# Matmul order in the two-term EO product and the evacuation wait of the p1b product, in a fused RWKV-7 / sliding-window layer

A Trainium2 kernel in raw Bass, reviewed for correctness before it was run.

## The reference

~~~python
import functools
import jax, jax.numpy as jnp
from jax import lax
import numpy as np
D_MODEL = 1024
BATCH = 1
SEQ = 1024
DEPTH = 1
DEC_BATCH = 8
DEC_SEQ = 1
PAST_LEN = 8192
PAGE_SIZE = 128
MIX_WIDTH = D_MODEL
HEAD_DIM = 64
RWKV_WIDTH = MIX_WIDTH // 2
RWKV_HEADS = RWKV_WIDTH // HEAD_DIM
RWKV_DECAY_LORA = 64
RWKV_A_LORA = 64
RWKV_GATE_LORA = 128
RWKV_GN_EPS = 64e-5
SWA_WIDTH = MIX_WIDTH - RWKV_WIDTH
SWA_HEADS = SWA_WIDTH // HEAD_DIM
SWA_KV_HEADS = 2
SWA_GROUP = SWA_HEADS // SWA_KV_HEADS
WINDOW = 128
ROPE_THETA = 10000.0
ATTN_SCALE = HEAD_DIM ** -0.5
D_FF = 2816
CONV_WIDTH = 3
NORM_EPS = 1e-6
MASK_VALUE = -1e30
RWKV_SIZES = (RWKV_WIDTH, RWKV_WIDTH, RWKV_WIDTH, RWKV_DECAY_LORA, RWKV_A_LORA, RWKV_GATE_LORA)
RWKV_COLS = sum(RWKV_SIZES)
SWA_SIZES = (SWA_WIDTH, SWA_KV_HEADS * HEAD_DIM, SWA_KV_HEADS * HEAD_DIM)
PROJ_COLS = RWKV_COLS + sum(SWA_SIZES)
kernel_name = 'hymba_rwkv7_swa_sink_convffn_step'
def _offsets(sizes):
    return [int(s) for s in np.cumsum(sizes)[:-1]]
def _rmsnorm(x, g):
    xf = x.astype(jnp.float32)
    y = xf * lax.rsqrt(jnp.mean(xf * xf, axis=-1, keepdims=True) + NORM_EPS)
    return (y * g.astype(jnp.float32)).astype(x.dtype)
def _rope(x, pos):
    half = HEAD_DIM // 2
    inv = ROPE_THETA ** (-jnp.arange(half, dtype=jnp.float32) / half)
    ang = pos.astype(jnp.float32)[:, None] * inv[None, :]
    cos = jnp.cos(ang)[None, :, None, :]
    sin = jnp.sin(ang)[None, :, None, :]
    x1 = x[..., :half].astype(jnp.float32)
    x2 = x[..., half:].astype(jnp.float32)
    return jnp.concatenate([x1 * cos - x2 * sin, x2 * cos + x1 * sin], axis=-1).astype(x.dtype)
def _wkv_scan(r, w, k, v, kk, a, S0):
    def step(S, inp):
        r_t, w_t, k_t, v_t, kk_t, a_t = inp
        sa = jnp.einsum('bhvk,bhk->bhv', S, -kk_t)
        S = (S * w_t[:, :, None, :] + sa[..., None] * (kk_t * a_t)[:, :, None, :]
             + v_t[..., None] * k_t[:, :, None, :])
        return S, jnp.einsum('bhvk,bhk->bhv', S, r_t)
    xs = tuple(jnp.swapaxes(t, 0, 1) for t in (r, w, k, v, kk, a))
    S_T, o = lax.scan(step, S0, xs)
    return S_T, jnp.swapaxes(o, 0, 1)
def _rwkv7(p, prev_row, S0, P):
    B, T, _ = p.shape
    f32 = jnp.float32
    prev = jnp.concatenate([prev_row[:, None, :].astype(p.dtype), p[:, :-1]], axis=1)
    xm = p + (prev - p) * P['rwkv_mu']
    r, k, v, wd, ad, gd = jnp.split(xm, _offsets(RWKV_SIZES), axis=-1)
    w_log = -jax.nn.softplus(-(P['rwkv_w0'] + jnp.tanh(wd) @ P['rwkv_w_up']).astype(f32)) - 0.5
    decay = jnp.exp(-jnp.exp(w_log))
    a = jax.nn.sigmoid((P['rwkv_a0'] + ad @ P['rwkv_a_up']).astype(f32))
    g = (jax.nn.sigmoid(gd) @ P['rwkv_g_up']).astype(f32)
    heads = lambda t: t.reshape(B, T, RWKV_HEADS, HEAD_DIM)
    kf = k.astype(f32)
    kk = heads(kf * P['rwkv_k_k'].astype(f32))
    kk = kk / jnp.maximum(jnp.sqrt(jnp.sum(kk * kk, axis=-1, keepdims=True)), 1e-12)
    kf = heads(kf * (1.0 + (a - 1.0) * P['rwkv_k_a'].astype(f32)))
    rf, vf, a, decay = heads(r.astype(f32)), heads(v.astype(f32)), heads(a), heads(decay)
    S_T, o = _wkv_scan(rf, decay, kf, vf, kk, a, S0.astype(f32))
    mu = jnp.mean(o, axis=-1, keepdims=True)
    var = jnp.mean(jnp.square(o - mu), axis=-1, keepdims=True)
    o = ((o - mu) * lax.rsqrt(var + RWKV_GN_EPS)).reshape(B, T, RWKV_WIDTH)
    o = o * P['rwkv_ln_w'].astype(f32) + P['rwkv_ln_b'].astype(f32)
    bonus = (jnp.sum(rf * kf * P['rwkv_r_k'].astype(f32), axis=-1, keepdims=True) * vf).reshape(B, T, RWKV_WIDTH)
    out = ((o + bonus) * g).astype(p.dtype)
    return out, S_T.astype(S0.dtype), p[:, -1]
def _sink_attention(q, k, v, qpos, kpos, sinks):
    s = jnp.einsum('...qkgd,...skd->...kgqs', q, k, preferred_element_type=jnp.float32) * ATTN_SCALE
    diff = qpos[..., :, None] - kpos[..., None, :]
    valid = (diff >= 0) & (diff < WINDOW) & (kpos[..., None, :] >= 0)
    s = jnp.where(valid[..., None, None, :, :], s, MASK_VALUE)
    sink = sinks.astype(jnp.float32).reshape(SWA_KV_HEADS, SWA_GROUP)[:, :, None, None]
    m = jnp.maximum(jnp.max(s, axis=-1, keepdims=True), sink)
    e = jnp.exp(s - m)
    prob = e / (jnp.sum(e, axis=-1, keepdims=True) + jnp.exp(sink - m))
    return jnp.einsum('...kgqs,...skd->...qkgd', prob.astype(v.dtype), v)
def _swa_prompt(q, k, v, sinks):
    B, T, _, _ = q.shape
    nb = T // WINDOW
    qb = q.reshape(B, nb, WINDOW, SWA_KV_HEADS, SWA_GROUP, HEAD_DIM)
    kb = k.reshape(B, nb, WINDOW, SWA_KV_HEADS, HEAD_DIM)
    vb = v.reshape(B, nb, WINDOW, SWA_KV_HEADS, HEAD_DIM)
    pad = ((0, 0), (1, 0), (0, 0), (0, 0), (0, 0))
    kc = jnp.concatenate([jnp.pad(kb[:, :-1], pad), kb], axis=2)
    vc = jnp.concatenate([jnp.pad(vb[:, :-1], pad), vb], axis=2)
    qpos = jnp.arange(T, dtype=jnp.int32).reshape(nb, WINDOW)
    kpos = qpos[:, :1] - WINDOW + jnp.arange(2 * WINDOW, dtype=jnp.int32)[None, :]
    o = _sink_attention(qb, kc, vc, qpos, kpos, sinks)
    keep = min(WINDOW, T)
    return o.reshape(B, T, SWA_WIDTH), k[:, -keep:], v[:, -keep:]
def _swa_sample(q, k, v, sinks, cache_k, cache_v):
    B, T, _, _ = q.shape
    L = cache_k.shape[1]
    kc = jnp.concatenate([cache_k.astype(k.dtype), k], axis=1)
    vc = jnp.concatenate([cache_v.astype(v.dtype), v], axis=1)
    kpos = PAST_LEN - L + jnp.arange(L + T, dtype=jnp.int32)
    qpos = PAST_LEN + jnp.arange(T, dtype=jnp.int32)
    o = _sink_attention(q.reshape(B, T, SWA_KV_HEADS, SWA_GROUP, HEAD_DIM), kc, vc, qpos, kpos, sinks)
    return o.reshape(B, T, SWA_WIDTH), kc[:, -L:], vc[:, -L:]
def _conv_ffn(h, conv_prev, P):
    T = h.shape[1]
    u = h @ P['ffn_w_up']
    ext = jnp.concatenate([conv_prev.astype(u.dtype), u], axis=1)
    z = P['ffn_conv_b']
    for j in range(CONV_WIDTH):
        z = z + ext[:, j:j + T] * P['ffn_conv_w'][j]
    za, zb = jnp.split(z, 2, axis=-1)
    return (jax.nn.silu(za) * zb) @ P['ffn_w_down'], ext[:, T:]
def _layer(x, c, pos, wkv0, shift0, conv0, attend, P):
    B, T, _ = x.shape
    mod = jax.nn.silu(c) @ P['w_ada'] + P['b_ada']
    sh1, sc1, g1, sh2, sc2, g2 = jnp.split(mod[:, None, :], 6, axis=-1)
    h = _rmsnorm(x, P['norm_pre_mix']) * (1.0 + sc1) + sh1
    proj = h @ P['w_in']
    p_rwkv, q, k, v = jnp.split(proj, _offsets((RWKV_COLS,) + SWA_SIZES), axis=-1)
    y_rwkv, wkv_T, shift_T = _rwkv7(p_rwkv, shift0, wkv0, P)
    q = _rope(q.reshape(B, T, SWA_HEADS, HEAD_DIM), pos)
    k = _rope(k.reshape(B, T, SWA_KV_HEADS, HEAD_DIM), pos)
    v = v.reshape(B, T, SWA_KV_HEADS, HEAD_DIM)
    y_swa, kbuf, vbuf = attend(q, k, v, P['swa_sinks'])
    mix = jnp.concatenate([y_rwkv, y_swa], axis=-1) @ P['w_out']
    x = x + g1 * _rmsnorm(mix, P['norm_post_mix'])
    h2 = _rmsnorm(x, P['norm_pre_ffn']) * (1.0 + sc2) + sh2
    ff, conv_T = _conv_ffn(h2, conv0, P)
    x = x + g2 * _rmsnorm(ff, P['norm_post_ffn'])
    return x, (wkv_T, shift_T, kbuf, vbuf, conv_T)
def setup_inputs(seed: int = 0) -> dict:
    key = jax.random.key(seed)
    ks = iter(jax.random.split(key, 48))
    L = DEPTH
    win = min(WINDOW, PAST_LEN)
    def nrm(shape, scale=1.0):
        return jax.random.normal(next(ks), shape, jnp.float32) * scale
    def unif(shape, lo, hi):
        return jax.random.uniform(next(ks), shape, jnp.float32, lo, hi)
    return {
        'x_prompt': nrm((BATCH, SEQ, D_MODEL)),
        'x_sample': nrm((DEC_BATCH, DEC_SEQ, D_MODEL)),
        'state_rwkv_wkv': nrm((L, DEC_BATCH, RWKV_HEADS, HEAD_DIM, HEAD_DIM), 0.3),
        'state_rwkv_shift': nrm((L, DEC_BATCH, RWKV_COLS)),
        'cache_swa_k': nrm((L, DEC_BATCH, win, SWA_KV_HEADS, HEAD_DIM)),
        'cache_swa_v': nrm((L, DEC_BATCH, win, SWA_KV_HEADS, HEAD_DIM)),
        'state_ffn_conv': nrm((L, DEC_BATCH, CONV_WIDTH - 1, 2 * D_FF)),
        'c_prompt': nrm((BATCH, D_MODEL)),
        'c_sample': nrm((DEC_BATCH, D_MODEL)),
        'w_ada': nrm((L, D_MODEL, 6 * D_MODEL), 0.5 * D_MODEL ** -0.5),
        'b_ada': nrm((L, 6 * D_MODEL), 0.01),
        'norm_pre_mix': 1.0 + nrm((L, D_MODEL), 0.05),
        'norm_post_mix': 1.0 + nrm((L, D_MODEL), 0.05),
        'norm_pre_ffn': 1.0 + nrm((L, D_MODEL), 0.05),
        'norm_post_ffn': 1.0 + nrm((L, D_MODEL), 0.05),
        'w_in': nrm((L, D_MODEL, PROJ_COLS), D_MODEL ** -0.5),
        'rwkv_mu': unif((L, RWKV_COLS), 0.0, 1.0),
        'rwkv_w0': unif((L, RWKV_WIDTH), -5.0, -1.0),
        'rwkv_w_up': nrm((L, RWKV_DECAY_LORA, RWKV_WIDTH), RWKV_DECAY_LORA ** -0.5),
        'rwkv_a0': nrm((L, RWKV_WIDTH), 0.1),
        'rwkv_a_up': nrm((L, RWKV_A_LORA, RWKV_WIDTH), RWKV_A_LORA ** -0.5),
        'rwkv_g_up': nrm((L, RWKV_GATE_LORA, RWKV_WIDTH), RWKV_GATE_LORA ** -0.5),
        'rwkv_k_k': 0.85 + nrm((L, RWKV_WIDTH), 0.05),
        'rwkv_k_a': 1.0 + nrm((L, RWKV_WIDTH), 0.05),
        'rwkv_r_k': nrm((L, RWKV_HEADS, HEAD_DIM), 0.1),
        'rwkv_ln_w': 1.0 + nrm((L, RWKV_WIDTH), 0.05),
        'rwkv_ln_b': nrm((L, RWKV_WIDTH), 0.01),
        'swa_sinks': nrm((L, SWA_HEADS), 0.5),
        'w_out': nrm((L, MIX_WIDTH, D_MODEL), MIX_WIDTH ** -0.5),
        'ffn_w_up': nrm((L, D_MODEL, 2 * D_FF), D_MODEL ** -0.5),
        'ffn_conv_w': nrm((L, CONV_WIDTH, 2 * D_FF), CONV_WIDTH ** -0.5),
        'ffn_conv_b': nrm((L, 2 * D_FF), 0.01),
        'ffn_w_down': nrm((L, D_FF, D_MODEL), D_FF ** -0.5),
    }
def reference(x_prompt, x_sample, state_rwkv_wkv, state_rwkv_shift, cache_swa_k, cache_swa_v,
              state_ffn_conv, c_prompt, c_sample, w_ada, b_ada, norm_pre_mix, norm_post_mix,
              norm_pre_ffn, norm_post_ffn, w_in, rwkv_mu, rwkv_w0, rwkv_w_up, rwkv_a0, rwkv_a_up,
              rwkv_g_up, rwkv_k_k, rwkv_k_a, rwkv_r_k, rwkv_ln_w, rwkv_ln_b, swa_sinks, w_out,
              ffn_w_up, ffn_conv_w, ffn_conv_b, ffn_w_down):
    B, T = x_prompt.shape[0], x_prompt.shape[1]
    Td = x_sample.shape[1]
    dt = x_prompt.dtype
    pos_p = jnp.arange(T, dtype=jnp.int32)
    pos_s = PAST_LEN + jnp.arange(Td, dtype=jnp.int32)
    yp, ys = x_prompt, x_sample
    new_p, new_s = [], []
    for l in range(DEPTH):
        P = dict(w_ada=w_ada[l], b_ada=b_ada[l], norm_pre_mix=norm_pre_mix[l],
                 norm_post_mix=norm_post_mix[l], norm_pre_ffn=norm_pre_ffn[l],
                 norm_post_ffn=norm_post_ffn[l], w_in=w_in[l], rwkv_mu=rwkv_mu[l],
                 rwkv_w0=rwkv_w0[l], rwkv_w_up=rwkv_w_up[l], rwkv_a0=rwkv_a0[l],
                 rwkv_a_up=rwkv_a_up[l], rwkv_g_up=rwkv_g_up[l], rwkv_k_k=rwkv_k_k[l],
                 rwkv_k_a=rwkv_k_a[l], rwkv_r_k=rwkv_r_k[l], rwkv_ln_w=rwkv_ln_w[l],
                 rwkv_ln_b=rwkv_ln_b[l], swa_sinks=swa_sinks[l], w_out=w_out[l],
                 ffn_w_up=ffn_w_up[l], ffn_conv_w=ffn_conv_w[l], ffn_conv_b=ffn_conv_b[l],
                 ffn_w_down=ffn_w_down[l])
        yp, st_p = _layer(yp, c_prompt, pos_p,
                          jnp.zeros((B, RWKV_HEADS, HEAD_DIM, HEAD_DIM), dt),
                          jnp.zeros((B, RWKV_COLS), dt),
                          jnp.zeros((B, CONV_WIDTH - 1, 2 * D_FF), dt),
                          _swa_prompt, P)
        ys, st_s = _layer(ys, c_sample, pos_s, state_rwkv_wkv[l], state_rwkv_shift[l],
                          state_ffn_conv[l],
                          functools.partial(_swa_sample, cache_k=cache_swa_k[l], cache_v=cache_swa_v[l]),
                          P)
        new_p.append(st_p)
        new_s.append(st_s)
    wkv_p, shift_p, k_p, v_p, conv_p = [jnp.stack(a) for a in zip(*new_p)]
    wkv_s, shift_s, k_s, v_s, conv_s = [jnp.stack(a) for a in zip(*new_s)]
    return (yp, ys, wkv_p, shift_p, k_p, v_p, conv_p, wkv_s, shift_s, k_s, v_s, conv_s)
_drawn_inputs = setup_inputs
def setup_inputs(seed=0):
    import zlib
    import numpy as np
    out = dict(_drawn_inputs(seed))
    spreads = {}
    factors = {'norm_post_mix': 3.951,
     'norm_post_ffn': 3.874,
     'rwkv_ln_w': 4.051,
     'rwkv_ln_b': 27.116,
     'swa_sinks': 8.0,
     'ffn_conv_b': 8.0}
    for name, (base, spread) in spreads.items():
        noise = np.random.default_rng([zlib.crc32(name.encode()), seed]).standard_normal(out[name].shape)
        drawn = base * np.exp(spread * noise) if base else spread * noise
        out[name] = __import__('jax').numpy.asarray(drawn.astype(out[name].dtype))
    for name, factor in factors.items():
        out[name] = (out[name] * factor).astype(out[name].dtype)
    return out
~~~

## The kernel before

This version failed with a data race:

~~~text
PsumBankConflict: PSUM bank conflict (core 0): Activation READ(ps) and the earlier PE WRITE(ps) both use PSUM bank 0, partitions 0-31, and nothing orders them: the earlier instruction is PE instruction #2048 and engine Activation is only synchronized with PE instructions through #2035. Two engines may not access one 2048-byte PSUM bank within the same 32-partition quadrant at the same time, reads included and whether or not their bytes overlap (here partitions 0-63 on PE and 0-127 on Activation): the bank is one single-ported RAM per partition and the hardware does not arbitrate. On trn2 the NEFF runs to completion and NRT reports TRAINIUM_NC_ERROR_TYPE_PSUM_COLLISION (NRT_EXEC_COMPLETED_WITH_ERR, code 1004), a colliding read can return corrupted data and a colliding Activation or DVE write is mostly dropped; measured for every pairing of a PE write, an Activation read or write and a DVE read or write in one block, clean across quadrants and across banks. Order the two with a semaphore wait, or put them on different banks. (neuron-cc's scheduler fences such pairs, in a pass concourse does not run; Tile serializes the accesses to each PSUM bank.)
Prior Instruction I-2747 :  PE Matmult out=[dt.float32@ps_set+448:[[4096, 64], [1, 64]]] in=[dt.float32@cst_49_set:[[909, 64], [1, 64]], dt.float32@UNI_97_set+2432:[[7168, 64], [1, 64]]] start_tensor_calc=True stop_tensor_calc=True tile_size=(64, 64) tile_position=(0, 0) 
[cut]
~~~

Parts that the change does not touch are left out, as marked.

~~~python
from contextlib import ExitStack
import numpy as np
import concourse.bass as bass
from concourse import mybir
F32 = mybir.dt.float32
F32R = mybir.dt.float32r
U32 = mybir.dt.uint32
BF16 = mybir.dt.bfloat16
ALU = mybir.AluOpType
ACT = mybir.ActivationFunctionType
AX = mybir.AxisListType
P = 128
D = 1024
KD = D // P
T = 1024
NS = 8
N = T + NS
SL = N // 3
HD = 64
RW = 512
NJ = RW // P
RC = 14
PC = 20
FF = 2816
FC = FF // P
CW = 3
C = 64
NCH = T // C
NT = T // P
PW = N + 2
PO = 2
KAPPA = float(np.exp(np.float32(-0.5)))
NORM_EPS = 1e-6
GN_EPS = 64e-5
MASKED = -1e30
NORM_FLOOR = 1e-24
SCALE = HD ** -0.5
BLK = 16
D_STEPS = 4 + 2 * (BLK - 2) + 4
ORDER = (18, 14, 15, 16, 17, 19, 12, 13, 0, 4, 8, 1, 5, 9, 2, 6, 10, 3, 7, 11)
ROTATED = (18, 14, 15, 16, 17)
CONSTS = [("ident", P), ("pick9", 9), ("headsum", P), ("ones", P), ("beyond", C),
          ("after", C), ("upto", C), ("eye", C), ("half", 2), ("side", 2), ("window", 2 * P)]
PARAMS = [("b_ada", 48), ("norm_pre_mix", 8), ("norm_post_mix", 8), ("norm_pre_ffn", 8),
# ... lines 45 to 53 left out
CONST_AT, CONST_N = columns(CONSTS)
PARAM_AT, PARAM_N = columns(PARAMS)
def build_program(nc, io):
    ctx = ExitStack()
    with ctx:
# ... lines 59 to 70 left out
        def sem(name):
            return ctx.enter_context(nc.semaphore(name))
# ... lines 73 to 96 left out
        rope = PT[:, 10:12, PO:PW]
        (VJ, EB, VI, BN, KN, vTm, LT, MkT, DA, dtmp), at = place([
            ("VJ", [P, 2, NCH, C], F32), ("EB", [P, N + 64], F32), ("VI", [P, 2, NCH, C], F32), ("BN", [P, 2, NCH, C], F32),
            ("KN", [P, 2, NCH, C], F32), ("vTm", [P, NCH, C], F32), ("LT", [P, NCH, C], F32), ("MkT", [P, NCH, C], F32),
            ("DA", [P, BLK, BLK], F32), ("dtmp", [P, 64], F32)], REM)
        assert at <= RING - 3 * 4 * T
# ... lines 103 to 106 left out
        AFF_R, READS = (UNI[:, 0:2], UNI[:, 3:5]), (UNI[:, 1:3], UNI[:, 2:4])
        ST, ET = UNI[:, 5], UNI[:, 6]
        VJ, VI, BN, KN, vTm, LT, MkT, KB, Dm, DT, MP = (x[:] for x in (VJ, VI, BN, KN, vTm, LT, MkT, KB, Dm, DT, MP))
        bT, NbT = (BN[:, 0], BN[:, 1]), (BN[:, 1], BN[:, 0])
        kTm, NkT = (KN[:, 0], KN[:, 1]), (KN[:, 1], KN[:, 0])
        Bx, Beta = EB[:, 0:N], EB[:, 0:T].rearrange("p (u c) -> p u c", c=C)
        diagonals = VJ.rearrange("p n (z u) c -> p (n z) (u c)", z=2)
        MdA, MdB = (diagonals[:, x].rearrange("p (c y) -> p c y", y=32) for x in (0, 1))
        (F0, F1), FB = place([("F0", [P, N], F32), ("F1", [P, N], F32)], at)
# ... lines 116 to 138 left out
        x1_dram = nc.dram_tensor("x1_dram", [P, KD, N], F32).ap()
        scr_a = nc.dram_tensor("scr_a", [6, NS, RW], F32).ap()
        scr_o = nc.dram_tensor("scr_o", [NS, 8, 2, 32], F32).ap()
        def unit(f):
            return f[:, 0:T].rearrange("p (u c) -> p u c", c=C)
        ps = ctx.enter_context(nc.psum_tensor("ps", [P, 8, 512], F32))
# ... lines 145 to 174 left out
        S = {}
# ... lines 176 to 179 left out
        def by_parity(x):
            return x.rearrange("p (z u) c -> p z u c", z=2)
        def place_of(c):
            return 8 * (c // 8) + 4 * (c % 2) + c % 8 // 2
        def bank_of(c):
            return 2 * (c // 8) + c % 2
        HEADS = (slice(0, HD), slice(HD, P))
        SAMPLE_STEPS = 9
        PREP = ("decay", "rate", "norm", "kf", "rkk", "kk", "bonus", "scan", "exps", "alpha", "kappa", "beta",
                "ends")
        QUARTERS = ("p1a", "p2a", "Q", "EO", "AR")
        ONCE = ("values",)
# ... lines 192 to 231 left out
        SIGNALS = {
            "unit_mm": {"values": ["p_values"], "p1a": ["p1a_mm"], "p1b": ["p1b_mm"], "p0": ["p0_mm"], "p2a": ["p2a_mm"],
                        "p2b": ["p2b_mm"], "W1": ["W1_mm"], "X": ["X_mm"], "J1": ["J1_mm"], "J2": ["J2_mm"], "J3": ["J3_mm"],
                        "Q": ["Q_mm"], "EO": ["EO_mm"], "AR": ["AR_mm"]},
# ... lines 236 to 246 left out
        COUNTS, HOME = {}, {}
# ... lines 248 to 263 left out
        JOBS = 2 * FC + KD * (FC // 2)
        block = ctx.enter_context(nc.Block())
        ADA_A, ADA_B = 16, 32
        @block.sync
        def _(sp):
# ... lines 269 to 271 left out
            for n in range(4):
                dma(raw[:, n], io["ada"][n], raw_in[n])
            for i, (dst, src) in enumerate([(cst, "consts"), (low16, "low16"), (par, "params"), (shift_st, "shift_st"),
                                            (lora, "lora"), (g_up, "g_up")]):
                dma(dst[:], io[src], consts_in)
# ... lines 277 to 354 left out
            def tile(src, slot, count):
                if count is not None:
                    sp.wait_ge(s("w3_lo"), count)
                dma(raw3[:, slot], src, s(f"raw3_in{slot}"))
            for m, c in enumerate((0, FC, 1, FC + 1)):
                if m == 3:
                    for k in range(KD):
# ... lines 362 to 366 left out
            with sp.Fori(1, FC // 2) as i:
                for x, (name, off) in enumerate((("up", 0), ("down", -2), ("down", -1), ("up", FC), ("up", 1),
                                                 ("up", FC + 1))):
                    tile(one(io[name], i * 2 + off), (1 + x) % 3, i * 6 + (x - 4))
# ... lines 371 to 384 left out
        XG = [PT[:, 12, PO:PW], PT[:, 18, PO:PW], dif[:, 0], dif[:, 1]]
        POOL_FROM = 5
        @block.tensor
        def _(pe):
            def ada_tile(n, bank, loads):
                pe.wait_ge(raw_in[n % 4], loads * 16)
                for x in range(2):
                    k = n % 4 * 2 + x
                    strip = slice(32 * (k % 4), 32 * (k % 4) + 32)
                    mm = nc.tensor.matmul(ps[strip, bank, :], cTs[:, k, :], raw[:, n % 4, x * 512:(x + 1) * 512],
                                          start=(k < 4), stop=(k >= 4))
                mm.then_inc(ada_used, 1)
            def ada_turn(g, bank, at):
                pe.wait_ge(s("ada_row"), g + 1)
                for i in range(4):
                    mm = nc.tensor.matmul(ps[:, bank, at + i * 9:at + i * 9 + 9], ada_row[:, i * P:(i + 1) * P],
                                          const("pick9"), start=True, stop=True)
                mm.then_inc(s("ada_turned"), 1)
            def product(bank_set, w, x, x_ready=None, order=range(KD)):
                for k in order:
                    if x_ready is not None:
                        pe.wait_ge(*x_ready(k))
                    for n, (a, b) in enumerate(((0, 0), (0, 1), (1, 0))):
                        for t in range(3):
                            mm = nc.tensor.matmul(ps[:, 3 * bank_set + t, 0:SL], w[:, a, k * P:(k + 1) * P],
                                                  x[:, k, b, t * SL:(t + 1) * SL],
                                                  start=(k == order[0] and n == 0), stop=(k == order[-1] and n == 2))
                return mm
            pe.wait_ge(silu_c, 1)
            for g in range(ADA_A // 4):
                for x in range(4):
                    ada_tile(4 * g + x, 6 + g % 2, g + 1)
                if g == 1:
                    pe.wait_ge(consts_in, 16 * 6)
                    pe.wait_ge(sq_used, KD)
                    for t in range(3):
                        mm = nc.tensor.matmul(ps[:, 3 + t, 0:SL], ones, sqA_sum[:, t * SL:(t + 1) * SL], start=True,
                                              stop=True)
                    mm.then_inc(sumsq_ready, 1)
# ... lines 424 to 432 left out
            for n in range(2):
                for i in range(4):
                    mm = nc.tensor.transpose(ps[:, 6 + n, i * P:(i + 1) * P],
                                             PT[:, 19, PO + (4 * n + i) * P:PO + (4 * n + i + 1) * P], ident)
                mm.then_inc(s("v_turns"), 1)
            pe.wait_ge(proj_out, PC)
            pe.wait_ge(s("v_turned"), 2)
            for i, c in enumerate((18, 19)):
                mm = nc.tensor.transpose(ps[0:NS, 6, i * P:(i + 1) * P], PT[:, c, PO + T:PW], ident)
            mm.then_inc(s("kvrow_turned"), 1)
            def scores(i):
# ... lines 444 to 446 left out
                for j in range(4):
                    for kv in range(2):
                        h = slice(HD * kv, HD * kv + HD)
                        mm = nc.tensor.matmul(ps[:, 2 * kv + j // 2, (j % 2) * 2 * P + lo:(j % 2 + 1) * 2 * P],
                                              PT[h, 14 + j, PO + i * P:PO + (i + 1) * P],
                                              PT[h, 18, PO + (i - 1) * P + lo:PO + (i + 1) * P], start=True, stop=True)
                        if j == 3:
                            mm.then_inc(s("scored"), 1)
            def turn_probs(u):
# ... lines 456 to 459 left out
                for j in range(4):
                    for kt in range(2):
                        if i == 0 and kt == 0:
                            continue
                        mm = nc.tensor.transpose(ps[:, 4 + j // 2, ((j % 2) * 2 + kt) * P:((j % 2) * 2 + kt + 1) * P],
                                                 S4[:, u % 4, j, kt * P:(kt + 1) * P], ident)
                mm.then_inc(s("probs_turns"), 1)
            def values(i):
# ... lines 468 to 473 left out
                for j in range(4):
                    for kt in kts:
                        for kv in range(2):
                            mm = nc.tensor.matmul(ps[HD * kv:HD * kv + HD, 6, j * P:(j + 1) * P],
                                                  VA[:, i - 1 + kt, HD * kv:HD * kv + HD], PR[:, kv, j, kt, :],
                                                  start=(kt == kts[0]), stop=(kt == 1))
# ... lines 480 to 496 left out
            def sample_attention(n):
                if n == 0:
                    pe.wait_ge(s("cache_in"), 32)
                    pe.wait_ge(s("masked"), 2 * NT)
                    for b in range(NS):
                        mm = nc.tensor.transpose(ps[:, b // 4, (b % 4) * P:(b % 4 + 1) * P], Kf[:, b, :], ident)
                    mm.then_inc(s("sk_turns"), 1)
                elif n == 1:
                    pe.wait_ge(s("sk_turned"), 1)
                    for b in range(NS):
                        for kv in range(2):
                            h = slice(HD * kv, HD * kv + HD)
                            mm = nc.tensor.matmul(ps[:, 2 + kv, b * 4:b * 4 + 4], KTs[h, b, :],
                                                  PT[h, 14:18, PO + T + b], start=True, stop=True)
                    mm.then_inc(s("s_scored"), 1)
                elif n == 2:
                    pe.wait_ge(s("s_copied"), 1)
                    nc.tensor.transpose(ps[0:64, 0, 0:P], sS[:], ident).then_inc(s("s_turns"), 1)
                elif n == 3:
                    pe.wait_ge(s("s_probs"), 1)
                    nc.tensor.transpose(ps[:, 2, 0:64], sP[:], ident[0:64, 0:64]).then_inc(s("s_turns"), 1)
                elif n == 4:
                    pe.wait_ge(s("s_turned"), 1)
                    for b in range(NS):
                        for kv in range(2):
                            mm = nc.tensor.matmul(ps[HD * kv:HD * kv + HD, 1, b * 4:b * 4 + 4],
                                                  Vf[:, b, HD * kv:HD * kv + HD], sPT[:, b * 8 + kv * 4:b * 8 + kv * 4 + 4],
                                                  start=True, stop=True)
                    mm.then_inc(s("s_valued"), 1)
                    pe.wait_ge(s("s_mixed"), 1)
            def by_head_sum(bank, src):
                for t in range(3):
                    mm = nc.tensor.matmul(ps[:, bank + t, 0:SL], bones, src[:, t * SL:(t + 1) * SL],
                                          start=True, stop=True)
                return mm
            def at_place(x):
                return lambda h, c: x[h, place_of(c)]
            def piece_of(piece, j, x):
                half = x // 2 if piece in QUARTERS else x
                first = x % 2 == 0 or piece not in QUARTERS
                par, n = j % 2, half_count(j, half)
                chunks = range(4 * x, 4 * x + 4) if piece in QUARTERS else range(8 * x, 8 * x + 8)
                def unit_product(side, stationary, moving, crossed):
                    for c in chunks:
                        for g in range(2):
                            m = moving(HEADS[g], c)
                            w = m.shape[1] * (m.shape[2] if len(m.shape) == 3 else 1)
                            at = 256 * side + c % 8 // 2 * w
                            mm = nc.tensor.matmul(ps[HEADS[g ^ (crossed and c % 2)], bank_of(c), at:at + w],
                                                  stationary(HEADS[g], c), m, start=True, stop=True)
                    if tells(piece, x):
                        mm.then_inc(signal(piece + "_mm"), 1)
                if piece == "decay":
# ... lines 550 to 554 left out
                    for t in range(3):
                        mm = nc.tensor.matmul(ps[:, 4 + t, 0:SL], lora[0:64, j * P:(j + 1) * P],
                                              PT[0:64, 12, PO + t * SL:PO + (t + 1) * SL], start=True, stop=True)
                    mm.then_inc(signal("p_decay"), 1)
                elif piece == "rate":
                    pe.wait_ge(*nth("sig_decay", j + 1))
                    for t in range(3):
                        mm = nc.tensor.matmul(ps[:, 4 + t, 0:SL], lora[64:P, j * P:(j + 1) * P],
                                              PT[64:P, 12, PO + t * SL:PO + (t + 1) * SL], start=True, stop=True)
                    mm.then_inc(signal("p_rate"), 1)
# ... lines 565 to 572 left out
                elif piece == "values":
                    pe.wait_ge(*nth("bonus", j + 1))
                    for c in chunks:
                        for g in range(2):
                            mm = nc.tensor.matmul(ps[HEADS[g ^ c % 2], 4 + c % 2, c // 2 * C:c // 2 * C + C],
                                                  PT[HEADS[g], 8 + j, PO + c * C:PO + (c + 1) * C], ident[HEADS[g], HEADS[g]],
                                                  start=True, stop=True)
                    if tells(piece, x):
                        mm.then_inc(signal("p_values"), 1)
                elif piece == "turn_sample":
                    pe.wait_ge(*nth("v_tokens", NJ))
                    pe.wait_ge(s("smp_ready"), NJ)
                    pe.wait_ge(*nth("exps", NJ))
                    for x in range(NJ):
                        mm = nc.tensor.transpose(ps[0:48, 6, x * P:(x + 1) * P], SMP[:, x].rearrange("p q b -> p (q b)"),
                                                 ident)
                    mm.then_inc(s("smp_turns"), 1)
                elif piece == "p1a":
                    if first:
                        pe.wait_ge(*nth("alpha", j + 1))
                        pe.wait_ge(*nth("beta", j + 1))
                        pe.wait_ge(*nth("ends_ready", j + 1))
                        if j >= 1:
                            pe.wait_ge(*nth("ar_out", n - 2))
                        else:
                            pe.wait_ge(s("s_mixed"), 1)
                    unit_product(0, lambda h, c: Beta[h, c], lambda h, c: READS[par][h, :, c], 1)
                elif piece == "p1b":
                    pe.wait_ge(s("aff"), j + 1)
                    pe.wait_ge(*nth("low_out", n))
                    pe.wait_ge(*nth("nbt_out", n))
                    unit_product(0, lambda h, c: Beta[h, c], lambda h, c: Aff[par][h, c], 1)
                elif piece == "p0":
                    unit_product(1, lambda h, c: Alpha[h, c], lambda h, c: ident[h, h], 1)
                elif piece == "p2a":
                    if first:
                        pe.wait_ge(*nth("kappa", j + 1))
                        pe.wait_ge(*nth("bt_out", n))
                        pe.wait_ge(*nth("at_out", n))
                    unit_product(0, lambda h, c: KB[h, c], lambda h, c: READS[par][h, :, c], 1)
                elif piece == "p2b":
                    pe.wait_ge(*nth("nkt_out", n))
                    unit_product(0, lambda h, c: KB[h, c], lambda h, c: Aff[par][h, c], 1)
                elif piece == "W1":
                    pe.wait_ge(*nth("kt_out", n))
                    pe.wait_ge(*nth("v_tokens", j + 1))
                    unit_product(1, at_place(MkT), at_place(vTm), 0)
                elif piece == "X":
                    pe.wait_ge(*nth("w1_out", n))
                    pe.wait_ge(*nth("d_ready", j + 1))
                    unit_product(0, at_place(LT), at_place(Dm), 0)
                elif piece == "J1":
                    pe.wait_ge(*nth("dt_ready", j + 1))
                    pe.wait_ge(*nth("x_out", n))
                    unit_product(1, at_place(MP), at_place(DT), 0)
                elif piece == "J2":
                    pe.wait_ge(*nth("j1_out", n))
                    unit_product(0, at_place(MP), at_place(LT), 0)
                elif piece == "J3":
                    pe.wait_ge(*nth("j2_out", n))
                    unit_product(1, at_place(MP), at_place(MkT), 0)
                elif piece == "Q":
                    if first:
                        pe.wait_ge(*nth("j3_out", n))
                    unit_product(0, at_place(LT), lambda h, c: VI[h, :, place_of(c)], 0)
                elif piece == "EO":
                    if first:
                        pe.wait_ge(*nth("q_out", n))
                    for term, (stat, mov) in enumerate(((VJ[:, 1], BN), (vTm, KN))):
                        for c in chunks:
                            for g in range(2):
                                mm = nc.tensor.matmul(ps[HEADS[g ^ c % 2], bank_of(c), c % 8 // 2 * P:c % 8 // 2 * P + P],
                                                      stat[HEADS[g], place_of(c)], mov[HEADS[g], :, place_of(c)],
                                                      start=(term == 0), stop=(term == 1))
                    if tells(piece, x):
                        mm.then_inc(signal("EO_mm"), 1)
                elif piece == "AR":
                    if first:
                        pe.wait_ge(*nth("o_part", n))
                    unit_product(0, at_place(VJ[:, 0]), lambda h, c: BN[h, :, place_of(c)], 1)
            def chain(j, c):
                if c == 0:
                    pe.wait_ge(*nth("e_out", 2 * j + 2))
                    if j >= 1:
                        pe.wait_ge(s("o_done"), 2 * j)
                elif c == 1:
                    pe.wait_ge(*nth("ar_out", 2 * j + 2))
                pe.wait_ge(s("state_ready"), NCH * j + c)
                for h in HEADS:
                    mm = nc.tensor.matmul(ps[h, 7, 0:C], ET[h, place_of(c)], ident[h, h], start=True, stop=(c == 0))
                if c >= 1:
                    for h in HEADS:
                        mm = nc.tensor.matmul(ps[h, 7, 0:C], Aff[j % 2][h, c], ST[h, c - 1], start=False, stop=True)
                mm.then_inc(s("state_mm"), 1)
            def outer(j, half):
                if half == 0:
                    pe.wait_ge(s("state_ready"), NCH * (j + 1))
                else:
                    pe.wait_ge(s("o_done"), 2 * j + 1)
                for c in range(max(1, 8 * half), 8 * half + 8):
                    for h in HEADS:
                        mm = nc.tensor.matmul(ps[h, 7, c % 8 * C:c % 8 * C + C], ST[h, c - 1], R[j % 2][h, c],
                                              start=True, stop=True)
                mm.then_inc(s("outer_mm"), 1)
            for j in range(-1, NJ + 1):
                for piece, x in order(j):
                    if piece == "sample":
                        sample_attention(x)
                    elif piece == "chain":
                        chain(j - 1, x)
                    elif piece == "outer":
                        outer(j - 1, x)
                    else:
                        piece_of(piece, j + 1 if piece in PREP else j, x)
            pe.wait_ge(s("or_in"), 16)
            for j in range(NJ):
                mm = nc.tensor.transpose(ps[:, 5, j * NS:(j + 1) * NS], OR[:, j * P:(j + 1) * P], ident[0:NS, 0:NS])
            mm.then_inc(s("or_turns"), 1)
            pe.wait_ge(s("o_sample"), 1)
            pe.wait_ge(s("o_done"), 2 * NJ)
            pe.wait_ge(s("sig_g"), 1)
            def gn_gate(j, bank):
                for t in range(3):
                    mm = nc.tensor.matmul(ps[:, bank + t, 0:SL], g_up[:, j * P:(j + 1) * P],
                                          PT[:, 13, PO + t * SL:PO + (t + 1) * SL], start=True, stop=True)
                mm.then_inc(s("gn_gate"), 1)
            def gn_mean(j, bank):
                by_head_sum(bank, PT[:, 8 + j, PO:PW]).then_inc(s("gn_mean"), 1)
            def gn_var(j, bank):
                pe.wait_ge(s("gn_square"), j + 1)
                by_head_sum(bank, XG[j]).then_inc(s("gn_var"), 1)
            gn_mean(0, 0)
            gn_mean(1, 3)
            pe.wait_ge(s("centred"), 1)
            gn_var(0, 0)
            pe.wait_ge(s("centred"), 2)
            gn_mean(2, 3)
            pe.wait_ge(s("gn_log"), 1)
            gn_var(1, 0)
# ... lines 712 to 735 left out
            def total_of_squares(bank_set, most, added, last, count):
                pe.wait_ge(s("sq_added"), added)
                for src, start in ((most, True), (last, False)):
                    if not start:
                        pe.wait_ge(s("sq_c"), count)
                    for t in range(3):
                        mm = nc.tensor.matmul(ps[:, 3 * bank_set + t, 0:SL], ones, src[:, t * SL:(t + 1) * SL],
                                              start=start, stop=not start)
                mm.then_inc(s("sq_total"), 1)
            pe.wait_ge(s("out_out"), KD)
            total_of_squares(0, sqs, KD - 1, sq2[:, (KD - 1) % 2], KD)
            for k in range(KD):
                pe.wait_ge(s("sq_c"), KD + k + 1)
                for t in range(3):
                    mm = nc.tensor.matmul(ps[:, 3 + t, 0:SL], ones, sq2[:, k % 2, t * SL:(t + 1) * SL],
                                          start=(k == 0), stop=(k == KD - 1))
                mm.then_inc(s("sq_summed"), 1)
# ... lines 753 to 758 left out
            def down(i, w3):
                pe.wait_ge(s("w3_lo"), w3)
                pe.wait_ge(s("g_lo"), i * 2)
                for k in range(KD):
# ... lines 763 to 770 left out
                    for f in range(2):
                        w = spl3[:, (first + f) % 3]
                        for n, (a, b) in enumerate(((0, 0), (0, 1), (1, 0))):
                            for t in range(3):
                                mm = nc.tensor.matmul(ps[:, 3 * (down_set(i, y)) + t, 0:SL], w[:, a, k * P:(k + 1) * P],
                                                      act2[:, f, b, t * SL:(t + 1) * SL],
                                                      start=(f == 0 and n == 0), stop=(f == 1 and n == 2))
                    mm.then_inc(s("ffn_mm"), 1)
            LAST = FC // 2
# ... lines 780 to 803 left out
        def _(act):
# ... lines 805 to 904 left out
                elif n == 2:
                    act.wait_ge(s("s_maxed"), 1)
                    nc.scalar.activation(sP[:], sP[:], ACT.Exp, bias=nm[0:64, 0, 0:1], accum_out=den[0:64, 0, 0:1])
                    nc.scalar.activation(sk[0:64, 0, 0:1], sk[0:64, 0, 0:1], ACT.Exp).then_inc(s("s_exped"), 1)
                elif n == 3:
                    act.wait_ge(s("s_turns"), 2)
                    nc.scalar.activation(sPT[:], ps[:, 2, 0:64], ACT.Copy).then_inc(s("s_turned"), 1)
                elif n == 4:
                    act.wait_ge(s("s_valued"), 1)
                    nc.scalar.activation(PT[:, 14:18, PO + T:PW], ps[:, 1, 0:32].rearrange("p (b j) -> p j b", j=4),
                                         ACT.Copy).then_inc(s("s_mixed"), 1)
            def piece_of(piece, j, x):
                half = x // 2 if piece in QUARTERS else x
                par, n = j % 2, half_count(j, half)
                u = slice(8 * half, 8 * half + 8)
                side = const("side")
                if piece == "decay":
                    act.wait_ge(*nth("p_decay", j + 1))
                    if j >= 1:
                        act.wait_ge(*nth("exps", j))
                    nc.scalar.activation(slices(F0[:]), ps[:, 4:7, 0:SL], ACT.Sigmoid, bias=param("rwkv_w0", j)
                                         ).then_inc(signal("sig_decay"), 1)
                elif piece == "rate":
                    act.wait_ge(*nth("p_rate", j + 1))
                    if j >= 1:
                        act.wait_ge(*nth("beta", j))
                        act.wait_ge(*nth("alpha", j))
                        act.wait_ge(s("smp_ready"), j)
                    else:
                        act.wait_ge(s("kvp_out"), 16)
                        act.wait_ge(s("sc_ready"), 1)
                    nc.scalar.activation(slices(F1[:]), ps[:, 4:7, 0:SL], ACT.Sigmoid, bias=param("rwkv_a0", j)
                                         ).then_inc(signal("sig_rate"), 1)
                    nc.scalar.activation(F3, PT[:, 4 + j, PO:PW], ACT.Square, scale=param("rwkv_k_k", j)
                                         ).then_inc(signal("k_square"), 1)
                    act.wait_ge(*nth("sig_rate", j + 1))
                    nc.scalar.activation(F4, F1[:], ACT.Identity, bias=sc_mod[:, j:j + 1], scale=param("rwkv_k_a", j)
                                         ).then_inc(signal("k_rate"), 1)
                elif piece == "norm":
                    act.wait_ge(*nth("p_norm", j + 1))
                    nc.scalar.activation(slices(F3), ps[:, 4:7, 0:SL], ACT.Relu, bias=eps[:, 3:4]).then_inc(signal("k_floor"), 1)
                    act.wait_ge(*nth("k_floor", j + 1))
                    inverse_root(F3, F3, eps[:, 2:3], 1.0).then_inc(signal("k_norm"), 1)
                elif piece == "exps":
                    act.wait_ge(*nth("scan", j + 1))
                    act.wait_ge(*nth("p_bonus", j + 1))
                    if j >= 2:
                        act.wait_ge(s("outer_mm"), 2 * j - 2)
                    nc.scalar.activation(R[par].rearrange("p u c -> p (u c)"), F0[:, 0:T], ACT.Exp, scale=-KAPPA)
                    nc.scalar.activation(Bx[:, 0:T], F0[:, 0:T], ACT.Exp, scale=KAPPA)
                    nc.scalar.activation(SMP[:, j, 1, :], F0[:, T:N], ACT.Exp, scale=-KAPPA).then_inc(signal("exps"), 1)
                elif piece == "values":
                    act.wait_ge(*nth("p_values", j + 1))
                    if j >= 1:
                        act.wait_ge(*nth("EO_mm", 2 * j))
                    nc.scalar.activation(vTm.rearrange("p (e z u) c -> p z e (u c)", e=2, z=2),
                                         ps[:, 4:6, :].rearrange("p z (e x) -> p z e x", e=2), ACT.Copy).then_inc(signal("v_tokens"), 1)
                elif piece == "turn_sample":
                    act.wait_ge(s("smp_turns"), 1)
                    nc.scalar.activation(SM48, ps[0:48, 6, :], ACT.Copy).then_inc(s("sm48_ready"), 1)
                elif piece == "low":
                    act.wait_ge(*nth("p1a_mm", n))
                    nc.scalar.activation(MdA[:, u], two_wide(half)[:, :, 1 - par, 0:32], ACT.Identity, scale=side[:, 0:1]
                                         ).then_inc(signal("diag_out"), 1)
                elif piece == "p1b":
                    act.wait_ge(*nth("p1b_mm", n))
                    nc.scalar.activation(by_parity(bT[par][:, u]), narrow(half, 0), ACT.Copy).then_inc(signal("bt_out"), 1)
                elif piece == "p0":
                    act.wait_ge(*nth("p0_mm", n))
                    nc.scalar.activation(by_parity(VI[:, 0, u]), narrow(half, 1), ACT.Copy).then_inc(signal("at_out"), 1)
                elif piece == "p2b":
                    act.wait_ge(*nth("p2b_mm", n))
                    nc.scalar.activation(by_parity(kTm[par][:, u]), narrow(half, 0), ACT.Copy
                                         ).then_inc(signal("kt_out"), 1)
                elif piece == "W1":
                    act.wait_ge(*nth("W1_mm", n))
                    nc.scalar.activation(by_parity(VI[:, 1, u]), narrow(half, 1), ACT.Copy
                                         ).then_inc(signal("w1_out"), 1)
                elif piece == "spread":
                    for dst, src, turned, told in ((Dm, MdA, "d_turned", "d_ready"), (DT, MdB, "dt_turned", "dt_ready")):
                        act.wait_ge(*nth(turned, j + 1))
                        nc.scalar.activation(dst[:, :, 0:32], src, ACT.Identity, scale=side[:, 0:1])
                        nc.scalar.activation(dst[:, :, 32:C], src, ACT.Identity, scale=side[:, 1:2]
                                             ).then_inc(signal(told), 1)
                elif piece == "X":
                    act.wait_ge(*nth("X_mm", n))
                    nc.scalar.activation(by_parity(MP[:, u]), narrow(half, 0), ACT.Copy).then_inc(signal("x_out"), 1)
                elif piece == "Q":
                    act.wait_ge(*nth("Q_mm", n))
                    nc.scalar.activation(VJ[:, :, u].rearrange("p x u c -> p u x c"), two_wide(half), ACT.Copy
                                         ).then_inc(signal("q_out"), 1)
                elif piece == "EO":
                    act.wait_ge(*nth("EO_mm", n))
                    if j >= 1:
                        act.wait_ge(s("state_mm"), NCH * j)
                    out = two_wide(half)
                    nc.scalar.activation(ET[:, u], out[:, :, par], ACT.Copy).then_inc(signal("e_out"), 1)
                    o = PT[:, 8 + j, PO + half * 512:PO + half * 512 + 512].rearrange("p (u z c) -> p z u c", z=2, c=C)
                    nc.scalar.activation(o, by_parity(out[:, :, 1 - par]), ACT.Copy).then_inc(signal("o_part"), 1)
            for j in range(-1, NJ + 1):
                for piece, x in order(j):
                    if piece == "sample":
                        sample_attention(x)
                    elif piece not in ("chain", "outer", "solve") and tells(piece, x):
                        piece_of(piece, j + 1 if piece in PREP else j, x)
            act.wait_ge(s("or_turns"), 1)
            nc.scalar.activation(PT[:, 8:12, PO + T:PW], ps[:, 5, 0:4 * NS].rearrange("p (j b) -> p j b", b=NS),
                                 ACT.Copy).then_inc(s("o_sample"), 1)
            def gn_square(j):
                act.wait_ge(s("centred"), j + 1)
                nc.scalar.activation(XG[j], PT[:, j, PO:PW], ACT.Square).then_inc(s("gn_square"), 1)
            def gn_log(j):
                act.wait_ge(s("gn_var"), j + 1)
                nc.scalar.activation(slices(XG[j]), ps[:, 0:3, 0:SL], ACT.Ln, bias=eps[:, 1:2], scale=1.0 / HD
                                     ).then_inc(s("gn_log"), 1)
            def gn_std(j):
                act.wait_ge(s("gn_log"), j + 1)
                nc.scalar.activation(XG[j], XG[j], ACT.Exp, scale=-0.5).then_inc(s("gn_std"), 1)
            def mix_hi(k, row, signal):
                nc.scalar.activation(XS[:, k, 0], PT[:, row, PO:PW], ACT.Copy).then_inc(s(signal), 1)
            def whi_out(n):
                act.wait_ge(raw_in[n % 4], ((ADA_A + ADA_B + PC + n) // 4 + 1) * 16)
                whi(n % 2, n % 4)
            gn_square(0)
            act.wait_ge(s("wkvs_out"), 16)
            gn_square(1)
            gn_log(0)
            act.wait_ge(s("states_out"), 16 * NJ)
            act.wait_ge(s("o_done"), 2 * NJ)
            mix_hi(4, 14, "mix_hi_a")
            gn_square(2)
# ... lines 1036 to 1195 left out
        def _(dve):
# ... lines 1197 to 1344 left out
            def piece_of(piece, j, x):
# ... lines 1346 to 1359 left out
                elif piece == "rkk":
# ... lines 1361 to 1363 left out
                    else:
                        dve.wait_ge(*nth("p1b_mm", 2 * j))
                    nc.vector.scalar_tensor_tensor(Bx, r, param("rwkv_r_k", j), F4, ALU.mult, ALU.mult
                                                   ).then_inc(signal("rkk"), 1)
# ... lines 1368 to 1503 left out
            def normalised(j):
                Y = PT[:, j, PO:PW]
# ... lines 1506 to 1509 left out
            def gated(j, bank_set):
                Y = PT[:, j, PO:PW]
# ... lines 1512 to 1705 left out
def host_arrays(v):
# ... lines 1707 to 1724 left out
    for name, width in PARAMS:
        if name == "sinks":
            p = np.broadcast_to(v["swa_sinks"][0][None, :], (P, 8))
        elif name == "sink_rows":
            p = np.tile(v["swa_sinks"][0], 16)[:, None]
# ... lines 1730 to 1746 left out
OUTPUTS = [("o_y", [P, KD, N]), ("o_shift", [P, RC, NS + 1]), ("o_ks", [NS, P, P]), ("o_vs", [NS, P, P]),
# ... lines 1748 to 1761 left out
def kernel(**inputs):
# ... lines 1763 to 1766 left out
    io = {n: nc.dram_tensor(n, a.shape, mybir.dt.from_np(a.dtype), kind="ExternalInput").ap()
          for n, a in arrays.items()}
    for n, shape in OUTPUTS:
        io[n] = nc.dram_tensor(n, shape, F32, kind="ExternalOutput").ap()
# ... lines 1771 to 1774 left out
~~~

## The change

The chunked RWKV products share four PSUM banks: each half of the chunks owns two, and p1b and p0 use their left and right 256 columns. The change makes ScalarE copy p1b's result out only after p0, which writes the other side of the same banks, has also finished. It also reorders EO so that each pair of chunks, one per bank, receives both of its terms before the next pair starts. Each accumulation group is then closed before another group opens in its bank and quadrants.

~~~diff
--- before.py
+++ after.py
@@ -637,14 +637,15 @@
                     unit_product(0, at_place(LT), lambda h, c: VI[h, :, place_of(c)], 0)
                 elif piece == "EO":
                     if first:
                         pe.wait_ge(*nth("q_out", n))
-                    for term, (stat, mov) in enumerate(((VJ[:, 1], BN), (vTm, KN))):
-                        for c in chunks:
-                            for g in range(2):
-                                mm = nc.tensor.matmul(ps[HEADS[g ^ c % 2], bank_of(c), c % 8 // 2 * P:c % 8 // 2 * P + P],
-                                                      stat[HEADS[g], place_of(c)], mov[HEADS[g], :, place_of(c)],
-                                                      start=(term == 0), stop=(term == 1))
+                    for first_c in chunks[::2]:
+                        for term, (stat, mov) in enumerate(((VJ[:, 1], BN), (vTm, KN))):
+                            for c in (first_c, first_c + 1):
+                                for g in range(2):
+                                    mm = nc.tensor.matmul(ps[HEADS[g ^ c % 2], bank_of(c), c % 8 // 2 * P:c % 8 // 2 * P + P],
+                                                          stat[HEADS[g], place_of(c)], mov[HEADS[g], :, place_of(c)],
+                                                          start=(term == 0), stop=(term == 1))
                     if tells(piece, x):
                         mm.then_inc(signal("EO_mm"), 1)
                 elif piece == "AR":
                     if first:
@@ -966,9 +967,9 @@
                     act.wait_ge(*nth("p1a_mm", n))
                     nc.scalar.activation(MdA[:, u], two_wide(half)[:, :, 1 - par, 0:32], ACT.Identity, scale=side[:, 0:1]
                                          ).then_inc(signal("diag_out"), 1)
                 elif piece == "p1b":
-                    act.wait_ge(*nth("p1b_mm", n))
+                    act.wait_ge(*nth("p0_mm", n))
                     nc.scalar.activation(by_parity(bT[par][:, u]), narrow(half, 0), ACT.Copy).then_inc(signal("bt_out"), 1)
                 elif piece == "p0":
                     act.wait_ge(*nth("p0_mm", n))
                     nc.scalar.activation(by_parity(VI[:, 0, u]), narrow(half, 1), ACT.Copy).then_inc(signal("at_out"), 1)
~~~

## The check

The check is the build for the chip, then a run in the instruction-level simulator with its race detector on. The run must end, and the outputs must be finite and agree with the reference within bounds. The ways it can end:

A. it passes
B. a data race: two accesses to the same memory (SBUF, PSUM or DRAM) that nothing orders, a PSUM bank conflict among them
C. a semaphore race: a wait that different increments can meet, or an increment or clear that is not ordered with a wait and can change what the wait sees
D. deadlock or hang: instructions wait on each other for ever, whether the build finds the cycle, the simulator stops, or the run times out
E. NaN or inf turns up in an output or on the way
F. wrong values: finite, but they differ from the reference by more than the check allows
G. a read of memory that was never written or still holds another tile's data, or an access out of bounds
H. the build refuses the kernel: no space, an operand or instruction that the hardware rules do not allow, or a check of the builder such as low-precision accumulation
I. the chip stops the program with an error

## The review, before the run

**Reported conflict.** The tool names PE #2048, writing bank 0 at column 448 on partitions 0-63. In p0, `at = 256 * side + c % 8 // 2 * w` with side 1 and w 64 gives 448 for c=6, g=0. That is the 13th matmul of p0, so p0 begins at #2036, directly after p1b's last matmul, #2035. ScalarE had waited only for p1b, and p0 has no wait of its own. The new `act.wait_ge(*nth("p0_mm", n))` covers both writers. The next PE write to those banks is p2a, which waits for `bt_out` and `at_out` at the same n. Closed.

**Deadlock from the later wait.** ScalarE now waits for a piece later in the order. p0 waits for nothing, and the numbering shows nothing on PE between p1b and p0 in the first half. For later j, a `chain` or `outer` between them would wait on `state_ready` or `o_done`. These come from DVE work on bank 7, not from a ScalarE step behind p1b. A prep piece between them, such as `rate` waiting for `sig_decay`, would close a cycle if ScalarE raised what it waits for behind the p1b copy. The first half at j=0 shows none, but `order` is not visible.

**Semaphore counts.** `p0_mm` is raised once per half, and the p0 copy already waits for the same value. `p1b_mm` is still raised and still used by DVE `rkk`. No increment is added or removed.

**EO accumulation.** `bank_of(c)` is `2*(c//8)+c%2`, so a pair (c, c+1) lies in two banks. The two g values write opposite 64-partition halves, so each bank × quadrant has one open group. With terms outermost, c=2's `start=True` cleared the written-bits of c=0 in the same bank, and term 1 then overwrote term 0. The Trainium skill's PSUM page states that a starting matmul clears bits over the whole bank on the quadrants it writes, but leaves the data. Closed groups therefore survive later starts, including the second quarter's. Four slots of 128 columns fill 512 exactly. `chunks[::2]` yields two pairs per quarter, and the increment stays on the last matmul.

**Row tiles.** In EO the even bank is always straight and the odd bank always crossed. Two row tiles never target one bank × quadrant. Safe.

**Other pieces on banks 0-3.**
- p1b waits for `low_out` and `nbt_out`; this passed in the earlier run for the first half.
- p2b waits for `nkt_out`, W1 for `kt_out`, X for `w1_out`, J1 for `x_out`, J2 for `j1_out`, J3 for `j2_out`.
- Q waits for `j3_out`, EO for `q_out`, AR for `o_part`, which follows both ScalarE reads of EO. The next p1a waits for `ar_out` at n-2, the same half.
- p0 was the only piece without such a wait.

**Other groups.** Attention `values` finishes each j before the next start. `chain` keeps its two heads in different quadrants. `product` gives each accumulating region its own bank.

**Banks 4-7.** `values` waits for `bonus`, `turn_sample` for `v_tokens`, and `chain` and `outer` for `state_ready` or `o_done`. The group-norm sums wait for `o_sample` before reusing bank 5. Safe where visible.

**SBUF.** `VJ` also holds `MdA` and `MdB`. ScalarE's `spread` reads them before its own Q copy overwrites them. `vTm` is rewritten only after `EO_mm`. The reorder reads the same operands under the same waits.

**Numerics and shapes.** Operands, dtypes and output slots are unchanged, and each sum has two terms.

**Least trust.** The stretch after p0 deserves least trust. The earlier run stopped there, so the detector had not passed the solve, the EO evacuation, the state chain or the FFN. The DVE reads of J1, J2, J3 and AR, and `order`, are hidden. A second conflict or a wrong value could still surface there.

Chances: A 0.60, B 0.15, C 0.02, D 0.06, E 0.02, F 0.11, G 0.02, H 0.01, I 0.01.

Forecast: A

## The result

The version passed the check.

## Why

**The reported race.** The earlier run decides this place. The tool named PE instruction #2048, writing `ps` at column 448 on partitions 0-63, while ScalarE was synchronized only through #2035. With `at = 256 * side + c % 8 // 2 * w`, side 1 and width 64, column 448 of bank 0 belongs to c=6, and g=0 gives partitions 0-63. The operand from `cst` fits p0's `ident`. In p0's first half c=6, g=0 is the 13th matmul, and 2035 + 13 = 2048. So p0 followed p1b on PE without a gap and wrote the right side of the banks whose left side ScalarE was copying.

The copy now waits with `act.wait_ge(*nth("p0_mm", n))`. PE finishes matmuls in program order, so that count covers p1b as well. Disjoint columns never protected the copy, because the conflict is by bank and 32-partition quadrant. The next PE writer, p2a, waits for `bt_out` and `at_out`, so both copies are done before the banks are written again.

**The later wait.** It would have deadlocked if PE needed a ScalarE result from behind the p1b copy before it could issue p0. p0 itself has no wait, and the run ended.

**The order inside EO.** `bank_of(c)` puts c and c+1 in different banks, and the two values of g go to different 64-partition halves. With `for first_c in chunks[::2]` outside the loop over `term`, each bank and quadrant has one open group. The Trainium skill's PSUM page says that a starting matmul clears written-bits over the whole bank on its quadrants but keeps the data. A closed group therefore survives the next start.

In the old order, c=2's start came between the two terms of c=0 in bank 0. The second term of c=0 would then overwrite the first. That fault would give wrong values on a chip, but the earlier run stopped at the race, so its effect was not seen. Pairing c with c+2 would reopen it, since both lie in one bank.

**Counts.** `mm.then_inc(signal("EO_mm"), 1)` stays outside all the loops and fires on the last matmul. `p0_mm` was already raised once per half for p0's own copy, so no increment had to be added. Moving the EO increment into the pair loop would have released `act.wait_ge(*nth("EO_mm", n))` too early.

**Reuse around EO.** Q's copy into `VJ` comes before EO through `q_out`. AR waits for `o_part`, which ScalarE raises after its other EO copy, and the printed `values` copy rewrites `vTm` behind `EO_mm`.

**What is not settled.** Both edits were run together. The pass does not show what the wait alone would have given, although on a chip the clearing rule predicts wrong values. The full `order` and the VectorE reads are among the lines left out; only the passing run covers them. The printed part of the message does not say which row j the failing copy belonged to.

## On a chip

No run on a chip is shown. The Trainium skill's page "ScalarE: Activation LUTs" gives a measured `exp` error of up to 165 ULP for inputs in [1,2). The bank ordering traced here rests on semaphores in the code and on PE's program order rather than on timing.

## The review in hindsight

The forecast was right. Two steps decided it. One matched the tool's instruction number and column to p0's 13th matmul, which showed that waiting for `p0_mm` covers both writers. The other went through the EO pairs by bank and quadrant and found one open group in each.

One step was thinner than it reads. On deadlock the review said that a `chain` or `outer` between p1b and p0 would wait on `state_ready` or `o_done`, and "These come from DVE work on bank 7, not from a ScalarE step behind p1b." The printed `chain` also waits for `e_out` at c=0, which ScalarE raises in EO, and for `ar_out` at c=1. The list was incomplete. `chain` is called with `j - 1`, so the awaited EO copy belongs to the previous row. That argument, together with the order of pieces, was part of what closing the point required. The origin of `state_ready` lies in lines left out; that it is VectorE was assumed.

The "least trust" paragraph rightly kept weight on B and F, because the earlier run had stopped before the later stages.

## What to carry to other kernels

When a copy reads one side of a PSUM bank, look for every later matmul, and every access by another engine, that touches any column of that bank in the same quadrants. Each of them must wait for the copy or, if it leaves the copied columns alone, the copy may wait for it instead. If the copy waits on a later piece, check that no instruction up to the end of that piece needs the copy's result or one from behind it, directly or through another engine.

When a sum of several matmuls is looped with the terms outermost, list the starting matmuls per bank and quadrant. On trn2 a second start in the same bank and quadrant between two terms of one sum drops what that sum held so far, without an error.
